# A change to a kernel

A Trainium2 kernel in Tile. Each change is traced through the code before it is run; then its result is given, and at the end why.

## The inputs

From the reference program:

~~~python
D_MODEL = 1024
BATCH = 1
SEQ = 1024
DEPTH = 1
FOX_HEADS = 8
FOX_HEAD_DIM = 128
FOX_WIDTH = FOX_HEADS * FOX_HEAD_DIM
FOX_BLOCK = 128
GDN_HEADS = 8
GDN_HEAD_K = 128
GDN_HEAD_V = 128
GDN_K_WIDTH = GDN_HEADS * GDN_HEAD_K
GDN_V_WIDTH = GDN_HEADS * GDN_HEAD_V
GDN_CONV = 4
GDN_CONV_CH = 2 * GDN_K_WIDTH + GDN_V_WIDTH
GDN_CHUNK = 64
D_FF = 2816
FFN_CONV = 3
EPS = 1e-6
IN_SIZES = (FOX_WIDTH, FOX_WIDTH, FOX_WIDTH, FOX_HEADS,
            GDN_K_WIDTH, GDN_K_WIDTH, GDN_V_WIDTH, GDN_HEADS, GDN_HEADS, GDN_V_WIDTH,
            D_MODEL, D_MODEL)
D_IN = sum(IN_SIZES)
kernel_name = "fox_gdn_parallel_hybrid_convffn"
_drawn_inputs = setup_inputs
def setup_inputs(seed: int = 0) -> dict:
    key = jax.random.key(seed)
    ks = jax.random.split(key, 20)
    L, D = DEPTH, D_MODEL
    nrm = jax.random.normal
    x = nrm(ks[0], (BATCH, SEQ, D), jnp.float32)
    norm_mix = 1.0 + 0.05 * nrm(ks[1], (L, D), jnp.float32)
    w_in = nrm(ks[2], (L, D, D_IN), jnp.float32) * D ** -0.5
    fox_f_bias = 3.0 + 0.5 * nrm(ks[3], (L, FOX_HEADS), jnp.float32)
    gdn_conv_w = nrm(ks[4], (L, GDN_CONV, GDN_CONV_CH), jnp.float32) * GDN_CONV ** -0.5
    gdn_a_log = jnp.log(jax.random.uniform(ks[5], (L, GDN_HEADS), jnp.float32, 1.0, 16.0))
    dt = jnp.exp(jax.random.uniform(ks[6], (L, GDN_HEADS), jnp.float32, math.log(1e-3), math.log(1e-1)))
    gdn_dt_bias = dt + jnp.log(-jnp.expm1(-dt))
    gdn_norm = 1.0 + 0.05 * nrm(ks[7], (L, GDN_HEAD_V), jnp.float32)
    w_branch_fox = nrm(ks[8], (L, FOX_WIDTH, D), jnp.float32) * FOX_WIDTH ** -0.5
    w_branch_gdn = nrm(ks[9], (L, GDN_V_WIDTH, D), jnp.float32) * GDN_V_WIDTH ** -0.5
    w_out = nrm(ks[10], (L, D, D), jnp.float32) * D ** -0.5
    norm_ffn = 1.0 + 0.05 * nrm(ks[11], (L, D), jnp.float32)
    w_up = nrm(ks[12], (L, D, 2 * D_FF), jnp.float32) * D ** -0.5
    ffn_conv_w = nrm(ks[13], (L, FFN_CONV, 2 * D_FF), jnp.float32) * FFN_CONV ** -0.5
    w_down = nrm(ks[14], (L, D_FF, D), jnp.float32) * D_FF ** -0.5
    norm_final = 1.0 + 0.05 * nrm(ks[15], (D,), jnp.float32)
    return {"x": x, "norm_mix": norm_mix, "w_in": w_in, "fox_f_bias": fox_f_bias,
            "gdn_conv_w": gdn_conv_w, "gdn_a_log": gdn_a_log, "gdn_dt_bias": gdn_dt_bias,
            "gdn_norm": gdn_norm, "w_branch_fox": w_branch_fox, "w_branch_gdn": w_branch_gdn,
            "w_out": w_out, "norm_ffn": norm_ffn, "w_up": w_up, "ffn_conv_w": ffn_conv_w,
            "w_down": w_down, "norm_final": norm_final}
def setup_inputs(seed=0):
    import zlib
    import numpy as np
    out = dict(_drawn_inputs(seed))
    spreads = {}
    factors = {'gdn_norm': 3.276}
    for name, (base, spread) in spreads.items():
        noise = np.random.default_rng([zlib.crc32(name.encode()), seed]).standard_normal(out[name].shape)
        drawn = base * np.exp(spread * noise) if base else spread * noise
        out[name] = __import__('jax').numpy.asarray(drawn.astype(out[name].dtype))
    for name, factor in factors.items():
        out[name] = (out[name] * factor).astype(out[name].dtype)
    return out
~~~

## The kernel

This version passes the check below. Parts that the changes do not touch are left out, as marked.

~~~python
from contextlib import ExitStack, nullcontext
import numpy as np
import concourse.bass as bass
import concourse.tile as tile
from concourse import mybir
from concourse.masks import make_identity
F32 = mybir.dt.float32
F32R = mybir.dt.float32r
AF = mybir.ActivationFunctionType
ALU = mybir.AluOpType
AX = mybir.AxisListType
PSUM = bass.MemoryType.PSUM
DRAM = bass.MemoryType.DRAM
P = 128
S = 1024
D = 1024
KD = D // P
NT = S // P
H = 8
NB = S // P
Q = P // 2
# ... lines 22 to 26 left out
NEG = -1e30
NVG = 4
VGW = 262
QSCALE = 128.0 ** -0.5
def take(gen, n):
    for _ in range(n):
# ... lines 33 to 42 left out
    out, live = [None] * len(gens), list(range(len(gens)))
# ... lines 44 to 52 left out
def finish(gen):
    for _ in gen:
        pass
DONE = object()
# ... lines 57 to 61 left out
EARLY = 4
class Block:
# ... lines 64 to 68 left out
    def split(self, hi, lo, src, lo_eng=None):
# ... lines 70 to 73 left out
    def operand(self, src, lo_eng=None):
# ... lines 75 to 89 left out
    def wsplit(self, src, lo_eng=None):
        wr = self.wload(src)
        return [self.operand(wr[:, 512 * i:512 * (i + 1)], lo_eng) for i in range(2)]
    def dense(self, src, ah, al, w=None):
# ... lines 94 to 126 left out
    def strassen(self, jobs, blk, lead=(), pace=1, first=None, later=None, then=None):
# ... lines 128 to 186 left out
        left, right = slice(0, 512), slice(512, 1024)
# ... lines 188 to 200 left out
        else:
            a = bank()
            yield from product(a, next(ops), blk["11"], True)
        p1 = None if summed(0) else copied("x1", a)
        for i, (_, _, done) in enumerate(jobs):
            c1 = chunk("c1")
            if summed(i):
                nc.scalar.copy(c1[:, left], summed(i))
            else:
                b = bank()
                yield from product(b, next(ops), blk["21"], True)
                v.tensor_tensor(c1[:, left], b, p1, ALU.add)
            advance()
            yield from product(a, next(ops), blk["t2"], False)
# ... lines 215 to 217 left out
            p7 = product(d, next(ops), blk["t3"], True)
            for _ in range(6 if i + 1 < len(lead) else 12):
                next(p7)
                yield
            advance()
            yield from product(a, next(ops), blk["t1"], False)
            w = copied("x3", a)
            yield from p7
            c2 = chunk("c2")
            v.tensor_tensor(c2[:, right], d, w, ALU.add)
            advance()
            if i + 1 < n:
                if i + 1 < len(lead):
                    a1 = lead[i + 1][0]
                else:
                    a1 = bank()
                    yield from product(a1, next(ops), blk["11"], True)
                p1 = None if summed(i + 1) else copied("x1", a1)
                advance()
            yield from product(a, next(ops), blk["22"], False)
            nc.scalar.copy(c1[:, right], a)
            rest.append(done(0, c1))
            advance()
            yield from product(d, next(ops), blk["t4"], False)
            v.tensor_tensor(c2[:, left], d, u, ALU.add)
            rest.append(done(1, c2))
# ... lines 244 to 246 left out
        if later is not None:
            later.extend(rest)
        else:
            for r in rest:
                finish(r)
    def blocks(self, pool, names):
        return {n: tuple(pool.tile([P, 4, 512], F32R, name=f"b{n}{x}") for x in "hl") for n in names}
    def block_sums(self, blk, x12, x22, sl, pool, first=None, pin=False):
# ... lines 255 to 261 left out
        t3 = temp()
        ins = v.tensor_tensor(t3, x22, x12, ALU.subtract)
        if pin:
            self.tc.keep_in_program_order(ins)
        put("t3", t3, v if first else g)
        t1 = temp()
        if first:
            v.tensor_tensor(t1, x12, first[0], ALU.subtract)
        else:
            hi, lo = parts("11")
            v.tensor_tensor(t1, x12, hi, ALU.subtract)
            v.tensor_tensor(t1, t1, lo, ALU.subtract)
        t2 = temp()
        v.tensor_tensor(t2, x22, t1, ALU.subtract)
        put("t1", t1, g)
        put("t2", t2, v if first else g)
        t4 = temp()
        if first:
            v.tensor_tensor(t4, first[1], t2, ALU.subtract)
        else:
            hi, lo = parts("21")
            v.tensor_tensor(t4, hi, t2, ALU.subtract)
            v.tensor_tensor(t4, t4, lo, ALU.add)
        put("t4", t4, v if first else g)
    def conv_halves(self, c, w):
        nc, n = self.nc, w.shape[-1]
        ts = []
        for j in range(2):
            t = self.ms.tile([P, 512], F32, tag="cv" if self.ncv else self.ms_tag, bufs=self.ncv or self.nms, name="cv")
            nc.scalar.activation(t, c[:, 512 * j:512 * (j + 1)], AF.Copy, scale=w[:, n - 1:n])
            ts.append(t)
            yield
            for s in range(1, n):
                lo = 0 if j else s
                nc.vector.scalar_tensor_tensor(t[:, lo:], c[:, 512 * j + lo - s:512 * (j + 1) - s], w[:, n - 1 - s:n - s],
                                               t[:, lo:], op0=ALU.mult, op1=ALU.add)
# ... lines 298 to 301 left out
    def rsqrt(self, out, x, mul, add):
# ... lines 303 to 308 left out
        elif n > 1:
            nh = nh.to_broadcast([out.shape[0], n])
        nc.gpsimd.tensor_tensor(out, out, nh, ALU.pow)
    def run(self):
        tc = self.tc
        def pool(stack, name, **kw):
            return stack.enter_context(tc.tile_pool(name=name, bufs=1, reuse_waits="tile", **kw))
        with ExitStack() as ctx:
            self.cp = ctx.enter_context(tc.tile_pool(name="const", bufs=1))
            self.dr = ctx.enter_context(tc.tile_pool(name="scratch", bufs=1, space=DRAM))
            self.constants()
            ctx.enter_context(tc.manual_schedule(engines={mybir.EngineType.PE}))
            psum, left, right = ExitStack(), ExitStack(), ExitStack()
# ... lines 322 to 326 left out
                    self.acc = pool(psum, "ps_acc", space=PSUM)
                self.ms = pool(psum, "ps_ms", space=PSUM)
                self.nms, self.nmm, self.ms_tag, self.ncv = small, mm, "ms", conv
            banks(8)
            blk = self.blocks(pool(right, "hn", side="right"), ("11", "21", "22", "t4"))
            self.st = pool(right, "stream", side="right")
            blk = self.head_in(blk, right)
            banks(2, 4, 2)
            self.wt = pool(right, "weights", side="right")
            self.nw = 4
            self.sx = pool(right, "sums", side="right")
            self.cx = pool(right, "outputs", side="right")
            self.nc_ = 3
# ... lines 340 to 346 stand in the diff
            self.z = []
            def merge_pools():
                left.close()
                self.wt = pool(ctx, "weights2")
                for half, stack in ((1, left), (0, zs)):
# ... lines 352 to 358 stand in the diff
            self.nms, self.ms_tag = 4, "b"
            self.br.append(pool(bs, "br1"))
            def merge_last():
                so.close()
# ... lines 363 to 368 stand in the diff
            blk.update(self.blocks(pool(first, "hn2a", side="right"), ("11", "21")))
            jobs, lead, ready = self.mix_out(blk, zs, lambda: pool(left, "hn2t"))
            self.sx = self.cx = pool(left, "sums2")
            self.nc_ = 3
            rest = []
            def down_inputs():
                first.close()
                return pool(right, "down_in", side="right")
            def down_main():
                left.close()
                return pool(left, "down")
            down = self.ffn_down(down_inputs, down_main, blk["22"])
            self.ffn_up(pool(left, "up"), jobs, blk, lead, ready, rest, down)
            for r in rest:
                finish(r)
            psum.close()
            self.mm = pool(psum, "ps_mm3", space=PSUM)
            finish(down)
            left.close()
            right.close()
            psum.close()
    def constants(self):
# ... lines 391 to 397 left out
        nc.gpsimd.affine_select(out=self.tri, in_=self.tri, compare_op=ALU.is_ge, fill=0.0, base=0,
                                pattern=[[1, P]], channel_multiplier=-1)
# ... lines 400 to 403 left out
    def parameters(self):
        nc, a, cp = self.nc, self.a, self.cp
        def load(name, shape, src):
            t = cp.tile(shape, F32, name=name)
            self.tc.keep_in_program_order(nc.sync.dma_start(t, src))
# ... lines 409 to 414 left out
        self.fb = load("fb", [P, H], a["fox_f_bias"].partition_broadcast(P))
        self.al = load("al", [P, H], a["gdn_a_log"].partition_broadcast(P))
        self.db = load("db", [P, H], a["gdn_dt_bias"].partition_broadcast(P))
# ... lines 418 to 431 left out
    def head_in(self, blk, right):
        tc, nc, a = self.tc, self.nc, self.a
        self.vd = self.dr.tile([S, D], F32, name="vd")
        self.sm = self.cp.tile([P, NT, 24], F32, name="sm")
        with tc.tile_pool(name="hin", bufs=1) as pool, ExitStack() as px:
            xp = px.enter_context(tc.tile_pool(name="xin", bufs=1))
            blk = dict(blk, **self.blocks(pool, ("12",)))
            def part(k, t):
                hi, lo = blk[f"{k // 4 + 1}{t // 4 + 1}"]
                sl = slice(t % 4 * P, (t % 4 + 1) * P)
                return hi[:, k % 4, sl], lo[:, k % 4, sl]
            def wgroup(g, eng):
                wh = pool.tile([P, KD * VGW], F32R, tag="vwh", bufs=2, name="vwh")
                wl = pool.tile([P, KD * VGW], F32R, tag="vwl", bufs=2, name="vwl")
                raw, cuts = [], [slice(q * 2 * VGW, (q + 1) * 2 * VGW) for q in range(4)]
                def high(q, pin):
                    raw.append(pool.tile([P, 2 * VGW], F32, tag="vwr", bufs=4, name="vwr"))
# ... lines 449 to 468 left out
            def rows(g, t, wh, wl):
                ps = self.small()
                o = ps[:, 0:VGW]
                for k in range(KD):
                    w_h, w_l = wh[:, k * VGW:(k + 1) * VGW], wl[:, k * VGW:(k + 1) * VGW]
                    hi, lo = part(k, t)
                    nc.tensor.matmul(o, hi, w_h, start=(k == 0), stop=False)
                    nc.tensor.matmul(o, hi, w_l, start=False, stop=False)
                    nc.tensor.matmul(o, lo, w_h, start=False, stop=(k == KD - 1))
                ev = pool.tile([P, VGW], F32, tag="vev", bufs=4, name="vev")
                nc.scalar.copy(ev, o)
                lo = 0
                if g == 0:
                    nc.vector.tensor_copy(self.sm[:, t, :], ev[:, 0:24])
                    lo = 24
                c0 = g * VGW + lo - 24
                nc.sync.dma_start(self.vd[t * P:(t + 1) * P, c0:c0 + VGW - lo], ev[:, lo:VGW])
            def columns(xn, t):
                tsl = slice(t % 4 * P, (t % 4 + 1) * P)
                for g in range(2):
# ... lines 489 to 495 left out
                    hi, lo = blk[f"{g + 1}{t // 4 + 1}"]
                    self.split(hi[:, :, tsl], lo[:, :, tsl], tmp)
            def whole(n, sl):
                t = pool.tile([P, 4, P], F32, tag="tw", bufs=2, name="tw")
                hi, lo = blk[n]
                nc.gpsimd.tensor_tensor(t, hi[:, :, sl].bitcast(F32), lo[:, :, sl].bitcast(F32), ALU.add)
                return t
            def warm(n):
                ps = self.small()
                for _ in range(n):
# ... lines 506 to 508 left out
            def xload():
                t = len(xs)
                xs.append(xp.tile([P, D], F32, tag="x", bufs=3, name="xt"))
# ... lines 512 to 516 left out
            for t in range(NT):
                xn = self.norm_rows(xs[t], xp, "x")
                if t == 0:
                    group = wgroup(0, nc.vector)
                    w0 = next(group)
                if t + 2 < NT:
                    xload()
                columns(xn, t)
                if t:
                    rows(0, t - 1, *w0)
                else:
                    finish(group)
                    warm(8)
                if t == NT - 2:
                    group = wgroup(1, nc.vector)
                    w1 = next(group)
                    finish(params)
# ... lines 534 to 540 stand in the diff
                    group = wgroup(g, nc.gpsimd)
                    w1 = next(group)
                w = w1
                finish(group)
                take(scalars, 1)
                for t in range(NT):
                    rows(g, t, *w)
                    if (g, t) == (2, 0):
                        self.pin = True
                        self.early = [self.wload(a["w_gdn"][i * H]) for i in range(2)]
                        self.pin = False
                    if t % 4 == 2 and g < 3:
                        sl = slice((2 * (g - 1) + t // 4) * P, (2 * (g - 1) + t // 4 + 1) * P)
                        self.block_sums(blk, whole("12", sl), whole("22", sl), sl, pool, pin=True)
        return {k: v for k, v in blk.items() if k != "12"}
    def scalars(self):
        tc, nc = self.tc, self.nc
        cp = self.cp
        def tl(name, h=H):
            return cp.tile([P, h, NT], F32, name=name)
# ... lines 561 to 563 left out
        def bc(x, h=H):
            return x.unsqueeze(2).to_broadcast([P, h, NT])
# ... lines 566 to 568 left out
        self.rows_d = self.dr.tile([2 * H * NT, P], F32, name="rows")
        with tc.tile_pool(name="scal", bufs=1) as pool:
            def tw(name):
                return pool.tile([P, 2 * H, NT], F32, name=name)
# ... lines 573 to 602 left out
            for t in range(1, NT):
# ... lines 604 to 621 left out
            nc.sync.dma_start(self.rows_d, rT)
        self.dump("gc", self.gc)
        self.dump("rows", self.rows_d)
    def row(self, pool, i, tag, bufs, tiles=slice(0, NT)):
        r = pool.tile([P, (tiles.stop - tiles.start) * P], F32, tag=tag, bufs=bufs, name=tag)
        self.nc.sync.dma_start(
            r, self.rows_d[i * NT + tiles.start:i * NT + tiles.stop, :].rearrange("t c -> (t c)").partition_broadcast(P))
        return r
    def project(self, blk, fox_pool):
        tc, nc, a = self.tc, self.nc, self.a
        dr, cp = self.dr, self.cp
        def spill(name, n=H):
            return [dr.tile([P, S], F32, name=f"{name}{h}") for h in range(n)]
# ... lines 635 to 638 left out
        self.q_d, self.k_d, self.gz_d = (spill(n) for n in ("qd", "kd", "gzd"))
# ... lines 640 to 645 left out
        halves = (slice(0, 512), slice(512, 1024))
        def conv(i, h):
            def gen(_, c):
                ts = yield from self.conv_halves(c, self.cw[:, i * H + h])
                r = pool.tile([P, S], F32, tag="r", bufs=4, name="r")
# ... lines 651 to 655 left out
                if all((j, h) in tiles for j in range(3)):
                    queue.append(products(h))
            return gen
        def spilled(dst):
            def gen(_, c):
# ... lines 661 to 663 left out
        def gate(e):
            def gen(_, c):
                for _ in range(3):
# ... lines 667 to 672 left out
        def gz(h):
            def gen(_, c):
                th = []
                for sl in halves:
                    th.append(self.small())
# ... lines 678 to 683 left out
        def products(h):
# ... lines 685 to 693 left out
                    t = pool.tile([P, 512], F32, tag="sp", bufs=3, name="sp")
# ... lines 695 to 708 left out
            def decay(g):
                t = gr[g].rearrange("p (n c) -> p n c", n=4)
                nc.gpsimd.affine_select(out=t, in_=t, compare_op=ALU.is_ge, fill=NEG, base=0,
                                        pattern=[[0, 4], [1, P]], channel_multiplier=-1)
# ... lines 713 to 729 left out
                    t = pool.tile([P, 512], F32, tag="sp", bufs=3, name="sp")
# ... lines 731 to 762 left out
        tiles, queue = {}, []
# ... lines 764 to 772 left out
        heads, wait, inv, prep, fox, left = 0, 24, None, None, None, len(jobs) * 84
        with ExitStack() as ix:
            for i, _ in enumerate(self.strassen(jobs, blk, pace=3)):
# ... lines 776 to 778 left out
                if heads < H:
                    if not queue:
                        wait = 24
                    elif wait:
                        wait -= 1
                    elif next(queue[0], DONE) is DONE:
# ... lines 785 to 789 left out
                elif inv is None:
# ... lines 791 to 795 left out
                    inv = self.inverse(ix.enter_context(tc.tile_pool(name="inv", bufs=1, reuse_waits="tile")))
                    begin, steps = left, 0
                elif prep is None:
                    if (begin - left) * INVERSE_STEPS >= (begin - 360) * steps:
                        steps += 1
                        if not take(inv, 1):
                            ix.close()
                            finish(sums)
                            prep = self.prepare_lead(ix.enter_context(tc.tile_pool(name="prep", bufs=1, reuse_waits="tile")))
                elif fox is None:
                    if left % 16 == 0 and not take(prep, 1):
                        ix.close()
                        ws.close()
                        fox = self.fox_first(fox_pool())
                        take(fox, 1)
                elif left in (180, 156) or left < 120 and left % 12 == 0:
                    take(fox, 1)
            finish(fox)
# ... lines 814 to 819 left out
    def inverse(self, ip):
# ... lines 821 to 829 left out
        for _ in range(3):
# ... lines 831 to 836 left out
        for s in range(2):
            sl = slice(s * Q, (s + 1) * Q)
            nc.vector.tensor_scalar(br[sl], ps[sl, sl], -1.0, None, op0=ALU.mult)
        for _ in range(4):
            yield
        for r in range(8):
            yield
            sl = slice(8 * r, 8 * r + 8)
# ... lines 845 to 848 left out
        for m in range(Q):
            n = m + 1
            for c0, c1 in inverse_pieces(m):
                r = c1 - c0
                tv = self.ms.tile([P, 512], F32, tag="cv", bufs=self.ncv, name="invt")[:, 0:r * n]
                tv = tv.rearrange("p (c i) -> p c i", c=r)
                tc.keep_in_program_order(
                    nc.vector.tensor_tensor(tv, z[:, m:n, 0:n].to_broadcast([P, r, n]),
                                            z[:, m, c0:c1].unsqueeze(2).to_broadcast([P, r, n]), ALU.mult))
                nc.vector.tensor_tensor(z[:, c0:c1, 0:n], z[:, c0:c1, 0:n], tv, ALU.add)
                yield
            if n % 16 == 0:
                sl = slice(n - 16, n)
                nc.gpsimd.affine_select(out=z[:, sl], in_=z[:, sl], compare_op=ALU.is_ge, fill=0.0, base=n - 16,
                                        pattern=[[1, 16], [-1, Q]], channel_multiplier=0)
                nc.sync.dma_start(self.x_d[sl].rearrange("m n i -> n m i"), z[0:Q, sl])
        for r in range(4):
            sl = slice(16 * r, 16 * r + 16)
# ... lines 867 to 877 left out
    def prepare_merge(self, pool):
# ... lines 879 to 881 left out
        for br in range(2):
            for k in range(4):
                for c in range(0, 512, 256):
# ... lines 885 to 887 left out
                    for half in range(2):
                        self.tc.keep_in_program_order(
                            nc.sync.dma_start(t[:, half], cut(a["w_branch"][KD * br + 4 * half + k])))
# ... lines 891 to 896 left out
    def prepare_lead(self, pool):
        nc, a = self.nc, self.a
        self.lead_d = [self.dr.tile([P, 1024], F32, name=f"lead{i}") for i in range(13)]
        left, right = slice(0, 512), slice(512, 1024)
        def load(src):
            t = pool.tile([P, 1024], F32, tag="raw", bufs=3, name="raw")
            nc.sync.dma_start(t, src)
            return t
        def parts(j, src):
            t = pool.tile([P, 1024], F32R, tag="parts", bufs=4, name="parts")
            self.split(t[:, left], t[:, right], src)
# ... lines 908 to 910 left out
        parts(0, w1[:, left])
        parts(1, w1[:, right])
        yield
        self.weight_sums(w1[:, left], w1[:, right], w2[:, left], w2[:, right])
        for j, t in enumerate((w1[:, left], w2[:, left], w2[:, right], w1[:, right])):
            parts(9 + j, t)
        for j in range(1, 5):
            w = load(a["w_up"][2 * FF_ORDER[j]])
            yield
            parts(2 * j, w[:, left])
            if j < 4:
                parts(2 * j + 1, w[:, right])
    def fox_load(self, dst, src):
# ... lines 924 to 933 stand in the diff
            self.tc.keep_in_program_order(self.nc.scalar.copy(hi[:, sl], raw))
            self.nc.gpsimd.tensor_tensor(lo[:, sl], raw, hi[:, sl].bitcast(F32), ALU.subtract)
    def fox_values(self):
        raw = self.vl.bitcast(F32)
        self.nc.gpsimd.tensor_copy(self.vf, raw[:, 3::4, :])
# ... lines 939 to 998 stand in the diff
        last = 4 * half + 3
        queue = []
        def product():
            j, off, ops = queue.pop(0)
            for i, (v, p) in enumerate(ops):
                nc.tensor.matmul(yps[:, off:], v, p[:, off:] if j < last else p,
                                 start=(j == 0 and i == 0), stop=(j == last))
        for j in range(last + 1):
            t0 = max(j, 4 * half)
            off = (t0 - 4 * half) * P
            tp = self.small()
            for t in range(t0, last + 1):
                o = (t - 4 * half) * P
                nc.tensor.transpose(tp[:, o:o + P], pts[t][:, j * P:(j + 1) * P], self.ident)
            if j < last:
                ph = pool.tile([P, 512], F32R, tag="ph", bufs=4, name="ph")
                pl = pool.tile([P, 512], F32R, tag="pl", bufs=4, name="pl")
                self.split(ph[:, off:], pl[:, off:], tp[:, off:])
                queue.append((j, off, ((vh[:, j, :], ph), (vh[:, j, :], pl), (vl[:, j, :], ph))))
            else:
                pf = pool.tile([P, P], F32, tag="pf", bufs=2, name="pf")
                nc.scalar.copy(pf, tp[:, off:])
                queue.append((j, off, ((vf[:, half, :], pf),)))
            if j >= 3:
                product()
            if j == last:
                product()
            yield
        product()
        yield
        product()
        ye = pool.tile([P, 512], F32, tag="ye", bufs=1, name="ye")
# ... lines 1031 to 1061 stand in the diff
        if True:
            def view(t):
                return t.rearrange("p (n c) -> p n c", n=NB)
            def load(dst, src):
                tc.keep_in_program_order(nc.sync.dma_start(dst, src))
            def prep(h):
                def load_input(dst, src):
                    if h:
                        load(dst, src)
                    else:
                        nc.sync.dma_start(dst, src)
                def ld(tag, src, bufs=3):
                    t = pool.tile([P, NB, P], F32, tag=tag, bufs=bufs, name=tag)
                    load_input(t, view(src))
# ... lines 1076 to 1083 left out
                xt = pool.tile([P, NB, P], F32, tag="sxt", bufs=3, name="sxt")
# ... lines 1085 to 1095 left out
                for t, f in ((vb, self.brk), (kt, self.dkl)):
                    for sl in (slice(0, 4), slice(4, 8)):
# ... lines 1098 to 1112 left out
            def scan(h):
                xt, kt, kT, vb, aq, qd = ready.pop(h)
                o = self.so.tile([P, NB, P], F32, tag="so", bufs=3, name="so")
                sumo = self.so.tile([P, NB], F32, tag="sumo", bufs=3, name="sumo")
                st = None
                for n in range(NB):
                    us = self.acc.tile([P, 512], F32, tag="us", bufs=3, name="us")
                    r = vb[:, n, :]
                    if n:
                        nc.tensor.matmul(us[:, 0:P], kT[:, n, :], st, start=True, stop=True)
# ... lines 1123 to 1131 left out
                    if n:
                        nc.tensor.matmul(op, qd[:, n, :], st, start=True, stop=False)
                    nc.tensor.matmul(op, aq[:, n, :], u, start=(n == 0), stop=True)
                    if n < NB - 1:
                        nc.tensor.matmul(us[:, 2 * P:3 * P], kt[:, n, :], u, start=True, stop=True)
                        s2 = pool.tile([P, P], F32, tag="ss", bufs=6, name="ss")
                        if n:
                            nc.vector.scalar_tensor_tensor(s2, st, self.egl[:, h, n:n + 1], us[:, 2 * P:3 * P],
# ... lines 1140 to 1142 left out
                        st = s2
# ... lines 1144 to 1148 left out
            def columns(h):
                o, sumo = outs.pop(h)
                gz = self.so.tile([P, S], F32, tag="sgz", bufs=1, name="sgz")
# ... lines 1152 to 1159 left out
                for sl in (slice(0, 4), slice(4, 8)):
                    g_.tensor_tensor(o[:, sl], o[:, sl], rs[:, sl].unsqueeze(2).to_broadcast([P, 4, P]), ALU.mult)
                yield
                for g in range(2):
# ... lines 1164 to 1167 left out
                    sl = slice(g * 512, (g + 1) * 512)
# ... lines 1169 to 1176 left out
            def stream(s):
                prev = iter(())
                for h in range(s, H, 2):
                    finish(preps.pop(h))
                    for i, _ in enumerate(scan(h)):
# ... lines 1182 to 1188 left out
                    finish(prev)
                    prev = columns(h)
                for _ in range(0 if s else 3):
                    take(prev, 1)
                    yield
                self.last.append(prev)
            def merge_loads():
                for k, tag in enumerate(("skt", "skT", "svt", "saq")):
                    t = pool.tile([P, NB, P], F32, tag=tag, bufs=3, name=tag)
                    t = t.rearrange("p n c -> p (n c)")
                    for n, sl in (("a11", slice(0, 512)), ("b11", slice(512, 1024))):
                        load(t[:, sl], self.merge_source(0, n, k))
                    self.br_raw.append(t)
            self.last, self.br_raw = [], []
            fox = self.fox(fp, pool)
# ... lines 1204 to 1220 stand in the diff
                i += 1
            before_last()
            for s in streams:
                finish(s)
            take(self.last[1], 1)
    def merge_block(self, pool, br, name, k):
        tag, bufs = (name, 4) if name in ("a11", "b11", "b12", "b21", "b22") else ("wa", 6)
        t = pool.tile([P, 512], F32, tag=tag, bufs=bufs, name=name)
        if name[0] == "s":
            i, j = {"s2": (0, 0), "s3": (0, 1), "s4": (1, 0), "s1": (1, 1)}[name]
            self.nc.sync.dma_start(t, self.ms_d[br][k][i][:, 512 * j:512 * (j + 1)])
            return t
        self.nc.sync.dma_start(t, self.merge_source(br, name, k))
        return t
    def merge_source(self, br, name, k):
# ... lines 1236 to 1238 left out
        src = self.a["w_branch"][KD * br + 4 * row + k] if name[0] == "a" else (self.yf_d, self.yg_d)[br][4 * row + k]
        return src[:, col * 512:(col + 1) * 512]
# ... lines 1241 to 1245 left out
    def merge_first(self, pool):
        self.br, self.br_first = [pool], []
        for k, t in enumerate(self.br_raw):
# ... lines 1249 to 1252 left out
            self.br_first.append((kept, parts))
    def merge(self, last_pool):
# ... lines 1255 to 1257 left out
        def gate(br, half, e, t):
            gt = self.br[2].tile([P, 512], F32, tag="g", bufs=4, name="g")
            nc.sync.dma_start(gt, self.gt_d[KD * br + e][:, half * 512:(half + 1) * 512])
            z = self.z[half][e]
# ... lines 1262 to 1265 left out
        for br in range(2):
# ... lines 1267 to 1273 left out
            def sums2(k):
                b11, b12, b22 = (get(n, k) for n in ("b11", "b12", "b22"))
                v.tensor_tensor(b11, b12, b11, subtract)
                t2 = blocks["t2", k] = temp(1, "t2")
                v.tensor_tensor(t2, b22, b11, subtract)
                g.tensor_tensor(b12, b22, b12, subtract)
            def sums7(k):
                v.tensor_tensor(get("b21", k), get("b21", k), blocks["t2", k], subtract)
# ... lines 1282 to 1304 left out
            plan = (("a11", "b11", "a", None, after1), ("a12", "b21", "b", sums2, after2),
                    ("s2", "t2", "a", None, after6), ("s3", "b12", "b", sums7, after7),
# ... lines 1307 to 1309 left out
            for n, (wn, yn, tag, sums, after) in enumerate(plan):
                fresh = n in (0, 1, 3)
                if fresh:
                    banks[tag] = [self.mm.tile([P, 512], F32, tag=tag, bufs=4, name=tag) for _ in range(4)]
                ps, last = banks[tag], []
                for k in range(4):
                    if br == n == 0:
                        blocks["b11", k], (w, y) = self.br_first[k]
                    elif br == 0 and n == 1:
# ... lines 1319 to 1327 left out
                    else:
                        last.append((k, 4, y, w, fresh))
                for i in range(4):
                    for args in last:
                        self.half_product(ps[i], i, *args)
                    after(i, ps[i])
                if br == n == 0:
                    finish(self.last[1])
                    last_pool()
    def tile_product(self, o, i, k, nk, w, yh, yl, js=range(2)):
        sl = slice(i * P, (i + 1) * P)
        for lhs, part, first, last in ((yh, 0, True, False), (yh, 1, False, False), (yl, 0, False, True)):
            for j in js:
                self.nc.tensor.matmul(o[j], lhs[:, sl], w[j][part],
                                      start=(first and k == 0), stop=(last and k == nk - 1))
    def half_product(self, o, i, k, nk, w, y, first):
        sl = slice(i * P, (i + 1) * P)
        (w_h, w_l), (y_h, y_l) = w, y
        for n, (lhs, rhs) in enumerate(((y_h, w_h), (y_h, w_l), (y_l, w_h))):
            self.nc.tensor.matmul(o, lhs[:, sl], rhs, start=(first and k == 0 and n == 0),
                                  stop=(k == nk - 1 and n == 2), skip_group_check=True)
    def rows_product(self, ps, *operands):
        for i, o in enumerate(ps):
            self.tile_product(o, i, *operands)
            yield
    def mix_out(self, blk, z0, t_pool):
        tc, nc, a = self.tc, self.nc, self.a
        self.h_d = [self.dr.tile([P, D], F32, name=f"hd{t}") for t in range(NT)]
        halves = (slice(0, 512), slice(512, 1024))
        with tc.tile_pool(name="mo", bufs=1, side="right", reuse_waits="tile") as pool:
# ... lines 1358 to 1392 left out
            def rows(t, ps, ht):
# ... lines 1394 to 1400 left out
                def steps():
# ... lines 1402 to 1405 left out
                    else:
                        x12, x22 = transposed(xn, 0, t), transposed(xn, 1, t)
                        yield
                        first = [kept[t - 4, g] for g in range(2)] if t >= 6 else None
# ... lines 1410 to 1429 left out
            first = self.strassen_lead(5, blk, z[0:2], (z[4], z[5], z[6], z[2]), lead)
# ... lines 1431 to 1438 left out
    def ffn_up(self, pool, jobs, blk, lead, first, later, then):
# ... lines 1440 to 1449 left out
        def put_parts(n, k, t):
            hi = pool.tile([P, 512], F32R, tag="hy", bufs=3, name="hy")
# ... lines 1452 to 1489 left out
    def ffn_down(self, input_pool, main_pool, spare):
        nc, a = self.nc, self.a
        v, g = nc.vector, nc.gpsimd
        left, right = slice(0, 512), slice(512, 1024)
        inputs = input_pool()
        pool = nfin = ss = None
        held = []
# ... lines 1497 to 1528 left out
            t = pool.tile([P, 512], F32, tag="t2", bufs=2, name="t2")
# ... lines 1530 to 1546 left out
        def add(t, sl, x, eng=v):
# ... lines 1548 to 1557 left out
        def output(t, ot, side=slice(0, D)):
# ... lines 1559 to 1603 left out
        def operands(n, k):
            name, _, weights, _ = plan[n]
# ... lines 1606 to 1615 left out
        def product(n):
            _, tag, _, after = plan[n]
# ... lines 1618 to 1622 left out
            ps, last = banks[tag], []
# ... lines 1624 to 1703 left out
~~~

## The check

Each version is built for the chip and then run in the instruction-level simulator with its race detector on. The run must end, and the outputs must be finite and agree with the reference within bounds. A version can fail by a data race, a semaphore race, a deadlock, NaN or inf, wrong values, a read of memory that it has not written, or a refusal by the build. The simulator fills memory that was never written with NaN and refuses most reads of bytes that still belong to an earlier tile. Tile gives a tile its slot at its first write; tiles of one tag take their slots in the order in which the code first writes them, while other ready work may be reordered; a deadlock over slots is found when the kernel is built. The race detector takes semaphore waits and drains, with what follows from them, as order. Queue order serves between TensorE's matmuls and transposes, except in the row-tile case below; on another engine it does not order a compute instruction's write after an earlier compute instruction's read, whatever the distance. It also counts as data races, when nothing orders them, two engines on one PSUM bank and 32-partition quadrant, reads included; two matmuls from different row tiles of one tiling mode into one bank and quadrant; and two Pool instructions in which different Q7 cores both read or both write the same 16 partitions, the cores being counted from each operand's start partition. A wait on an engine's compute instruction covers its earlier compute instructions. Most reads of SBUF or PSUM bytes last written under another tensor's name are refused, padding included.

## Change 1, to the kernel above

~~~diff
--- before.py
+++ after.py
@@ -340,7 +340,6 @@
             self.project(blk, lambda: pool(left, "fox_in"))
             right.close()
             banks(4)
-            self.st = pool(ctx, "stream2", side="right")
             so, sc = ExitStack(), ExitStack()
             self.so = pool(so, "so", side="right")
             zs, bs = ExitStack(), ExitStack()
@@ -352,7 +351,7 @@
                     zp = pool(stack, f"z{half}")
                     self.z.insert(0, [zp.tile([P, 512], F32, name=f"z{half}{e}") for e in range(KD)])
                 self.merge_first(pool(bs, "br0"))
-            self.mix([pool(left, f"fox{i}") for i in range(4)], pool(sc, "scan", side="right"), merge_pools)
+            self.mix([pool(left, f"fox{i}") for i in range(5)], pool(sc, "scan", side="right"), merge_pools)
             sc.close()
             psum.close()
             self.mm = self.ms = pool(psum, "ps_merge", space=PSUM)
@@ -363,6 +362,7 @@
                 self.br.append(pool(bs, "br2"))
             self.merge(merge_last)
             bs.close()
+            self.st = pool(ctx, "stream2", side="right")
             banks(2, 6)
             first = ExitStack()
             blk = self.blocks(pool(right, "hn2", side="right"), ("22",))
@@ -534,7 +534,7 @@
             rows(0, NT - 1, *w0)
             px.close()
             blk.update(self.blocks(right.enter_context(tc.tile_pool(name="hnt", bufs=1, side="right", reuse_waits="tile")),
-                                   ("t2", "t3", "t1")))
+                                   ("t1", "t2", "t3")))
             scalars = self.scalars()
             for g in range(1, NVG):
                 if g > 1:
@@ -924,10 +924,10 @@
         self.nc.sync.dma_start(dst.bitcast(F32), src)
     def fox_load_values(self, h):
         self.fox_load(self.vl, self.vd[:, h * P:(h + 1) * P].rearrange("(t p) d -> p t d", p=P))
-    def fox_query(self):
-        self.fox_parts(self.qh, self.ql)
-    def fox_key(self):
-        self.fox_parts(self.kh, self.kl)
+    def fox_query(self, h):
+        self.fox_parts(*self.sets[h % 2][0:2])
+    def fox_key(self, h):
+        self.fox_parts(*self.sets[h % 2][2:4])
     def fox_parts(self, hi, lo):
         for sl in (slice(0, 512), slice(512, 1024)):
             raw = lo[:, sl].bitcast(F32)
@@ -939,60 +939,72 @@
         for sl in (slice(0, 4), slice(4, 8)):
             self.tc.keep_in_program_order(self.nc.scalar.copy(self.vh[:, sl], raw[:, sl]))
             self.nc.gpsimd.tensor_tensor(self.vl[:, sl], raw[:, sl], self.vh[:, sl].bitcast(F32), ALU.subtract)
-    def fox_bias(self, h):
-        nc = self.nc
-        nc.sync.dma_start(self.cr, self.rows_d[(H + h) * NT:(H + h + 1) * NT, :].rearrange("t c -> (t c)")
-                          .partition_broadcast(P))
-        nc.gpsimd.affine_select(out=self.cd.rearrange("p (n c) -> p n c", n=NT),
-                                in_=self.cr.rearrange("p (n c) -> p n c", n=NT),
-                                compare_op=ALU.is_ge, fill=NEG, base=0, pattern=[[0, NT], [-1, P]],
+    def fox_bias(self, h, half):
+        nc, n = self.nc, NT // 2
+        cr, cd = self.bias(h, half)
+        r0 = (H + h) * NT + half * n
+        nc.sync.dma_start(cr, self.rows_d[r0:r0 + n, :].rearrange("t c -> (t c)").partition_broadcast(P))
+        nc.gpsimd.affine_select(out=cd.rearrange("p (n c) -> p n c", n=n), in_=cr.rearrange("p (n c) -> p n c", n=n),
+                                compare_op=ALU.is_ge, fill=NEG, base=0, pattern=[[0, n], [-1, P]],
                                 channel_multiplier=1)
+    def bias(self, h, half):
+        return (self.crh if half else self.sets[h % 2][4]), self.cd[half]
+    def fox_set(self, pool):
+        return ([pool.tile([P, S], F32R, name=n) for n in ("qh", "ql", "kh", "kl")]
+                + [pool.tile([P, 512], F32, name="crl")])
+    def fox_load_head(self, h):
+        _, ql, _, kl, _ = self.sets[h % 2]
+        self.fox_load(ql, self.q_d[h])
+        self.fox_load(kl, self.k_d[h])
+        self.fox_bias(h, 0)
     def fox_first(self, pool):
         self.fox_in = pool
-        self.qh, self.ql, self.kh, self.kl = (pool.tile([P, S], F32R, name=n) for n in ("qh", "ql", "kh", "kl"))
-        self.cr, self.cd = (pool.tile([P, S], F32, name=n) for n in ("cr", "cd"))
+        self.sets = [self.fox_set(pool)]
+        self.crh = pool.tile([P, 512], F32, name="crh")
+        self.cd = [pool.tile([P, 512], F32, name=f"cd{i}") for i in range(2)]
         self.vl = pool.tile([P, NT, P], F32R, name="vl")
-        self.fox_load(self.ql, self.q_d[0])
-        self.fox_load(self.kl, self.k_d[0])
-        self.fox_bias(0)
+        self.fox_load_head(0)
         self.fox_load_values(0)
+        self.fox_bias(0, 1)
         yield
-        self.fox_query()
+        self.fox_query(0)
         yield
-        self.fox_key()
+        self.fox_key(0)
         yield
         self.pts = []
         for t in range(EARLY):
             yield from self.probs(0, t, self.pts)
     def probs(self, h, t, pts):
-        nc, pool, qh, ql, kh, kl = self.nc, self.fox_in, self.qh, self.ql, self.kh, self.kl
+        nc, pool, (qh, ql, kh, kl, _) = self.nc, self.fox_in, self.sets[h % 2]
         n = (t + 1) * P
         tsl = slice(t * P, n)
-        w = n if t < 4 else n // 2
-        p = (pool if t < EARLY else self.probs_pool if t < 4 else self.probs_late).tile([P, n], F32, tag=f"p{t}", name=f"p{t}")
+        p = (pool if t < EARLY else self.probs_late).tile([P, n], F32, tag=f"p{t}", name=f"p{t}")
         mx = pool.tile([P, 4], F32, tag="mx", bufs=4, name="mx")
-        top = NEG
-        for lo in range(0, n, w):
+        top, i = NEG, 0
+        for half, lo in enumerate(range(0, n, 512)):
             sp = self.small()
-            sl = slice(lo, lo + max(w, 2 * P))
+            hi = min(lo + 512, n)
+            sl = slice(lo, max(hi, lo + 2 * P))
             o = sp[:, 0:sl.stop - lo]
             nc.tensor.matmul(o, qh[:, tsl], kh[:, sl], start=True, stop=False)
             nc.tensor.matmul(o, qh[:, tsl], kl[:, sl], start=False, stop=False)
             nc.tensor.matmul(o, ql[:, tsl], kh[:, sl], start=False, stop=True)
-            for c0, c1, src in ((lo, min(lo + w, t * P), self.cr), (max(lo, t * P), lo + w, self.cd)):
+            cr, cd = self.bias(h, half)
+            for c0, c1, src in ((lo, min(hi, t * P), cr), (max(lo, t * P), hi, cd)):
                 if c0 >= c1:
                     continue
-                i = (c0 > lo) + 2 * (lo > 0)
-                nc.vector.tensor_tensor_reduce(p[:, c0:c1], sp[:, c0 - lo:c1 - lo], src[:, c0:c1], 1.0, top,
+                nc.vector.tensor_tensor_reduce(p[:, c0:c1], sp[:, c0 - lo:c1 - lo], src[:, c0 - lo:c1 - lo], 1.0, top,
                                                ALU.add, ALU.max, mx[:, i:i + 1])
-                top = mx[:, i:i + 1]
-            yield
+                top, i = mx[:, i:i + 1], i + 1
+            if hi < n:
+                yield
         mm = pool.tile([P, 2], F32, tag="mm", bufs=4, name="mm")
         nc.vector.tensor_scalar(mm[:, 0:1], top, -QSCALE, None, op0=ALU.mult)
         nc.scalar.activation(p, p, AF.Exp, bias=mm[:, 0:1], scale=QSCALE, accum_out=mm[:, 1:2])
         nc.vector.reciprocal(mm[:, 1:2], mm[:, 1:2])
         nc.vector.tensor_scalar(p, p, mm[:, 1:2], None, op0=ALU.mult)
         pts.append(p)
+        yield
     def attend(self, h, half, pts):
         nc, pool, vh, vl, vf = self.nc, self.attend_pool, self.vh, self.vl, self.vf
         yps = self.acc.tile([P, 512], F32, tag="ya", bufs=1, name="ya")
@@ -1031,31 +1043,45 @@
         nc.scalar.copy(ye, yps)
         nc.sync.dma_start(self.yf_d[h][:, half * 512:(half + 1) * 512], ye)
     def fox(self, pools, scan_pool):
-        self.attend_pool, self.probs_late, values, self.probs_pool = pools
+        self.attend_pool, self.probs_late, values, other, _ = pools
         self.vh = values.tile([P, NT, P], F32R, name="vh")
         self.vf = scan_pool.tile([P, 2, P], F32, name="vf")
-        self.fox_values()
+        self.sets.append(self.fox_set(other))
+        pts = self.pts
         for h in range(H):
-            pts = [] if h else self.pts
-            for t in range(len(pts), NT):
-                yield from self.probs(h, t, pts)
-                if h and t == 4:
+            more, after = h + 1 < H, []
+            first, last = self.attend(h, 0, pts), self.attend(h, 1, pts)
+            def late():
+                for t in range(4, NT):
+                    yield from self.probs(h, t, pts)
+            def early():
+                for t in range(4 if more else 0):
+                    yield from self.probs(h + 1, t, after)
+            late, early = late(), early()
+            order = [first, late, late] * 4 + [first, early, early, early, last, last, last, early] + [last] * 6
+            for i, part in enumerate(order):
+                if i == 0:
+                    if h == 0:
+                        self.fox_values()
+                    if more:
+                        self.fox_load_head(h + 1)
+                elif i == 4 and h:
                     self.fox_values()
-            for half in range(2):
-                for i, _ in enumerate(self.attend(h, half, pts)):
-                    if h + 1 < H and half == 0:
-                        if i == 0:
-                            self.fox_load(self.ql, self.q_d[h + 1])
-                            self.fox_load(self.kl, self.k_d[h + 1])
-                            self.fox_bias(h + 1)
-                    elif h + 1 < H:
-                        if i == 1:
-                            self.fox_query()
-                        elif i == 4:
-                            self.fox_key()
+                elif more and i == 6:
+                    self.fox_query(h + 1)
+                elif more and i == 8:
+                    self.fox_key(h + 1)
+                if next(part, DONE) is not DONE:
                     yield
-            if h + 1 < H:
+                if i == 12:
+                    finish(first)
+                    if more:
+                        self.fox_bias(h + 1, 1)
+            for part in (first, late, early, last):
+                finish(part)
+            if more:
                 self.fox_load_values(h + 1)
+            pts = after
     def mix(self, fp, pool, before_last):
         tc, nc, a = self.tc, self.nc, self.a
         self.yf_d, self.yg_d = ([self.dr.tile([P, S], F32, name=f"{n}{h}") for h in range(H)] for n in ("yfd", "ygd"))
@@ -1204,17 +1230,17 @@
             streams = [stream(0), stream(1)]
             i = 0
             while take(fox, 1):
-                if i in (0, 9):
+                if i in (0, 6):
                     preps[i > 0] = prep(int(i > 0))
-                if i in (0, 8, 11):
+                if i in (0, 5, 8):
                     take(preps[0], 1)
-                elif i in (9, 16, 19):
+                elif i in (6, 14, 17):
                     take(preps[1], 1)
-                if i >= 21:
+                if i >= 19:
                     if i % 2:
                         for s in streams:
                             take(s, 1)
-                elif i >= 12 and i % 2:
+                elif i >= 9 and i % 2:
                     take(streams[0], 1)
                 if i == 180:
                     merge_loads()
~~~

### Trace

1. The hunks, in order.
 - `run`: `self.st = pool(ctx, "stream2", side="right")` moves from before `self.mix` to after `bs.close()`.
 - `run`: five `fox{i}` pools instead of four.
 - `head_in`: block names become `("t1", "t2", "t3")`.
 - `fox_query`, `fox_key`: take the head and use `self.sets[h % 2]`.
 - `fox_bias`: split into halves of 512 columns; buffers `crl` (one per set), `crh`, `cd0`, `cd1`.
 - `fox_first`, `probs`: use the sets; column pieces of 512; a yield after `pts.append(p)`.
 - `fox`: a second set in pool `fox3`; one interleaved list `order` of 26 entries.
 - `mix`: earlier trip numbers for `prep` and the streams.

2. `stream2`. Does anything use `self.st` between the old and the new place? The printed lines of `mix`, `scan`, `columns`, `merge_block` and `merge` take tiles from `pool`, `self.so`, `self.acc`, `self.br` and `self.mm`, never from `self.st`. Parts of `merge`, `wload` and `operand` are left out. On the right side, `sc` is closed after `mix` and `so` in `merge_last`, which `merge` calls; the `br` pools and `z` pools have no `side="right"`. So the new opening finds no printed pool still open on the right, and `hn2` stacks on it as before. No printed reader is orphaned.

3. Space. Apart from `p0`..`p3`, `mx` and `mm`, which do not change, the old `fox_in` held qh, ql, kh, kl at 4 KiB each, cr and cd at 4 KiB each and vl at 4 KiB: 28 KiB. The new one, again apart from these, holds 16 + 2 (`crl`) + 2 (`crh`) + 4 (`cd`) + 4 (`vl`) = 28 KiB. `fox3` gains 16 + 2 = 18 KiB; it was empty, since `t < EARLY` took every t below 4. `stream2` no longer overlaps it in time. The sizes of the scan and stream pools are in lines left out, so no total can be formed. The fifth pool receives no tile, as `fox3` formerly did.

4. Block names. `self.blocks` returns a dictionary, so each name still gets its own pair; only placement shifts. `block_sums` still writes by name.

5. Does `order` exhaust each generator properly?
 - `first` (`last = 3`): four loop yields, one after the loop, then the tail. Its entries are i = 0, 3, 6, 9, 12, and `finish(first)` at i = 12 runs the tail. Products: two at j = 3, two afterwards, four in all.
 - `late`: t = 4..7. With n = 640..1024 there are two pieces, one yield for `hi < n` and one after the append: eight in all, at i = 1, 2, 4, 5, 7, 8, 10, 11. `pts` has eight entries after i = 11.
 - `early`: one yield per t, at i = 13, 14, 15, 19.
 - `last`: i = 16, 17, 18, 20..25, nine entries for eight loop yields plus one; the final `finish` runs the tail. It reads `pts[4..7]`, already appended.
 On head 7 `early` is an empty range, so `next` gives `DONE` and there is no yield.

6. Closures: `late, early = late(), early()` binds generators whose bodies read `h`, `pts`, `after` and `more`. All are finished before `pts = after` and before `h` advances. No late binding changes their meaning.

7. Slots of the p tiles. Tags `p0`..`p3` have one buffer. Head h+1 writes `p0` at i = 13. Head h's transposes of `p0`..`p3` are all in `first`, since `last` uses `t0 = max(j, 4 * half)`, at least 4; they end at i = 9. `p4`..`p7` are rewritten by the next head from i = 1 on, after `finish(last)`. Each release precedes its next writer in program order, so the manual PE order forms no cycle. `ya` with one buffer: `first` copies it out at i = 12, and `last` first writes it at i = 20.

8. Query and key sets. At i = 0 of head h, `fox_load_head(h + 1)` loads ql and kl of set (h+1)%2. Its previous user, head h-1, finished `late` in its own turn. `fox_query(h + 1)` at i = 6 and `fox_key(h + 1)` at i = 8 write qh and kh before `early` reads them at i = 13. For head 0, set 0 is filled in `fox_first`; set 1 is appended in `fox` before any use. The five-item unpacking `(qh, ql, kh, kl, _)` matches `fox_set`.

9. Suspicion: `fox_bias(h + 1, 0)` at i = 0 overwrites `cd[0]`, which is not doubled, while head h's `late` is still to come. Does `late` read it? For t = 4, piece lo = 0, hi = 512: the first span is (0, min(512, 512)), from `crl` of set h%2; the second is (max(0, 512), 512), and `if c0 >= c1: continue` skips it. The same holds for t = 5..7. So `cd[0]` serves only t below 4, which for head h already ran. `crl` is per set.

10. `crh` and `cd[1]` are single too. They are read by `late` only, through i = 11, and refilled at i = 12. For head 0, `self.fox_bias(0, 1)` in `fox_first` fills them. The row range `r0 = (H + h) * NT + half * 4`, four rows, gives 512 columns; the select pattern `[[0, n], [-1, P]]` repeats the same triangle.

11. Piece indices. t = 4: second piece lo = 512, hi = 640, operand 512..768, `o` 256 wide, within one bank; spans are (512, 512), skipped, and (512, 640) from `cd[1][:, 0:128]`. t = 7: spans 512..896 from `crh[:, 0:384]` and 896..1024 from `cd[1][:, 384:512]`. t = 0: operand 0..256, span 0..128. `mx` uses at most three of four columns, each written before being `top`. No unwritten column of p reaches the exponential.

12. Values. `vl` for h+1 is loaded after `finish(last)`, so no product of head h is pending. `fox_values` runs at i = 4; the first read of vh is the product at j = 3, i = 9. For h = 0 it runs at i = 0. Engines here follow Tile's tracked accesses and waits, so program order of these accesses decides.

13. `mix`. Yield count: 7 × 26 + 22 = 204; before, head 0 gave 8 + 14 = 22 and the other seven 26 each, also 204. So `i == 180` still occurs and `merge_loads` fills `br_raw`. Stream 0 now starts at i = 9, after `prep` steps at 0, 5, 8; stream 1 at i = 19, after 6, 14, 17; each calls `finish(preps.pop(h))` first. At i = 180 the streams are slightly further along than before (86 and 81 steps against 84 and 80), which does not put the merge loads ahead of an earlier scan tile. Its sources, `w_branch` and `yf_d[0..3]`, are complete by head 4.

14. Weighing. No printed line yields a race, a stale read or a wrong index. The riskiest access is the early overwrite of the single `cd[0]`, closed by `if c0 >= c1: continue` for t of 4 and up. What remains is the unformable SBUF total and a hidden use of `self.st`. The forecast is a pass.

Verdict before the run: it passes the check (chance of passing: 80 in 100).

### Result

The version passed the check.

## Why change 1 passed

A near version deadlocked:

~~~text
DeadlockException: Deadlock detected!
Tile sxt_9207 (needed by I-9208, InstMemset from kernel.py::1109) is waiting for a slot of tag 'sxt' (without tag= or offset=, a tile's tag is its name) of pool 'scan' (bufs=3); all of that tag's slots are held by sxt_8410, sxt_8499, sxt_9006.
Tile sgz_9585 (needed by I-9586, InstDMACopy from kernel.py::1176) is waiting for a slot of tag 'sgz' (without tag= or offset=, a tile's tag is its name) of pool 'so' (bufs=1); all of that tag's slots are held by sgz_9396.
[cut]
~~~

From that version to this one:

~~~diff
--- before.py
+++ after.py
@@ -1074,6 +1074,8 @@
                 if next(part, DONE) is not DONE:
                     yield
-                if more and i == 12:
-                    self.fox_bias(h + 1, 1)
+                if i == 12:
+                    finish(first)
+                    if more:
+                        self.fox_bias(h + 1, 1)
             for part in (first, late, early, last):
                 finish(part)
~~~

The weakest place is the single accumulator slot `self.acc.tile([P, 512], F32, tag="ya", bufs=1, name="ya")`, shared by `first` and `last`, which now stand in one interleaved `order`. `first` has five yields. Its fifth `next`, at i = 12, stops after the third of four products; the fourth `product()`, the copy into `ye` and the store are still to come. `finish(first)` at i = 12 traces them. Only then does `last`, whose fourth `next` falls at i = 20, write its own `ya`.

The near version lacks that line, so the tail came only with `for part in (first, late, early, last)`. The matmul of `last` at i = 20 then needs the slot held by `first`, whose release needs a matmul placed later on TensorE. `tc.manual_schedule(engines={mybir.EngineType.PE})` keeps that order, so the two wait on each other. The printed message names `sxt_9207` and `sgz_9585`, not `ya`; these are likely scan work stuck behind the blocked TensorE order, and part of the message is cut. The rule comes from the code: one slot, a fixed TensorE order, and a release that must precede the next first write. In the kernel before the change, `for half in range(2)` ran each `attend` to its end, which protected the slot.

On a chip. No chip run of this version is shown, and a pass in the simulator leaves that open.

The trace in hindsight. The forecast was right. Step 7 decided it, with step 5: `ya` "with one buffer: `first` copies it out at i = 12, and `last` first writes it at i = 20". Recounting gives the same figures: 26 entries in `order`, nine for `last`, 204 trips, 86 and 81 stream steps against 84 and 80. Step 2 rested on left-out lines for users of `self.st`, and step 3 could not form the SBUF total; the pass settles both for the build and the simulator.

To carry over. When generators that share a one-slot PSUM tag are interleaved under a fixed TensorE order, count each one's `next` calls and check that the earlier holder's last matmul and its copy out are traced before the later one's first write.
